# A change to a kernel

A Trainium2 kernel in raw Bass. Each change is traced through the code before it is run; then its result is given, and at the end why.

## The inputs

From the reference program:

~~~python
D_MODEL = 1024
BATCH = 1
SEQ = 512
DEPTH = 2
GRID_W = 64
CTX_LEN = 256
N_MIXERS = 2
N_HEADS = 16
HEAD_DIM = D_MODEL // N_HEADS
NA_KH = 8
NA_KW = 16
SWA_KV_HEADS = 4
SWA_GROUP = N_HEADS // SWA_KV_HEADS
SWA_WINDOW = 128
SWA_BLOCK = 128
D_FF = 4 * D_MODEL
ROPE_BASE = 10000.0
NORM_EPS = 1e-6
NEG_INF = -1e30
N_NA_LAYERS = (DEPTH + 1) // 2
N_SWA_LAYERS = DEPTH // 2
EPS = 1e-6
DA_HEADS = 8
DA_QK_DIM = 64
DA_V_DIM = 2 * DA_QK_DIM
DA_WIDTH = DA_HEADS * DA_V_DIM
Q_BLOCK = 128
ML_HEADS = 4
ML_QK_DIM = 128
ML_V_DIM = 256
ML_WIDTH = ML_HEADS * ML_V_DIM
ML_CHUNK = 128
CONV_WIDTH = 4
SG_GROUPS = 8
SG_CHUNK = 128
SG_WIDTH = 2 * D_MODEL
SG_GROUP_DIM = SG_WIDTH // SG_GROUPS
EVEN_SIZES = (
    DA_HEADS * 2 * DA_QK_DIM,
    DA_HEADS * 2 * DA_QK_DIM,
    DA_WIDTH,
    DA_WIDTH,
    2 * ML_HEADS * ML_QK_DIM,
    ML_WIDTH,
    ML_HEADS,
    ML_HEADS,
    ML_WIDTH,
    ML_WIDTH,
)
EVEN_IN = sum(EVEN_SIZES)
ODD_SIZES = (SG_WIDTH, SG_WIDTH, SG_WIDTH)
def setup_inputs(seed=0):
    out = dict(first_inputs(seed))
    for name, value in second_inputs(seed + 1).items():
        if name != "x":
            out[name + "_2"] = value
    return out
def setup_inputs(seed=0):
    import zlib
    import numpy as np
    out = dict(_drawn_inputs(seed))
    spreads = {}
    factors = {'g_mix': 8.0,
     'g_mlp': 2.837,
     'na_q_gain': 8.0,
     'na_k_gain': 8.0,
     'na_rpb': 8.0,
     'swa_q_gain': 8.0,
     'swa_k_gain': 8.0,
     'swa_sink': 8.0,
     'l0_b_igate_2': 64.0,
     'l0_conv_b_2': 28.59,
     'l0_lambda_q1_2': 18.622,
     'l0_lambda_k1_2': 3.608,
     'l0_lambda_q2_2': 3.496,
     'l0_lambda_k2_2': 200.0,
     'l1_sg_norm_g_2': 29.44,
     'l0_pre_g_2': 3.869,
     'l0_b_fgate_2': 3.567,
     'l0_da_head_g_2': 8.0,
     'l0_ml_head_g_2': 8.0,
     'l0_post_g_2': 6.79,
     'l1_pre_g_2': 4.105,
     'l1_b_spatial_2': 7.535,
     'l1_post_g_2': 7.058}
    for name, (base, spread) in spreads.items():
        noise = np.random.default_rng([zlib.crc32(name.encode()), seed]).standard_normal(out[name].shape)
        drawn = base * np.exp(spread * noise) if base else spread * noise
        out[name] = __import__('jax').numpy.asarray(drawn.astype(out[name].dtype))
    for name, factor in factors.items():
        out[name] = (out[name] * factor).astype(out[name].dtype)
    return out
~~~

## The kernel

This version passes the check below. Parts that the changes do not touch are left out, as marked.

~~~python
from contextlib import ExitStack
import numpy as np
import concourse.bass as bass
from concourse import mybir
ALU = mybir.AluOpType
ACT = mybir.ActivationFunctionType
F32 = mybir.dt.float32
F32R = mybir.dt.float32r
AX_X = mybir.AxisListType.X
P = 128
DM = 1024
KT = DM // P
LAT = 512
# ... lines 14 to 53 left out
        self.sem, self.base = sem, CREDIT
    def plan(self, before=(), body=(), rounds=0, after=()):
# ... lines 56 to 60 left out
    def at(self, name, i=None, back=0):
        before, body, after = self.parts
        if name in before:
            return self.base + before.index(name) + 1
        if name in after:
            return self.base + len(before) + len(body) * self.rounds + after.index(name) + 1
        const = self.base + len(before) + body.index(name) + 1 - back * len(body)
        return i * len(body) + const
    def so_far(self, i=None):
        before, body, _ = self.parts
# ... lines 71 to 83 left out
        before, body, _ = self.parts
# ... lines 85 to 110 left out
def allocate(nc, ctx):
# ... lines 112 to 116 left out
    m.sem = sem
# ... lines 118 to 141 left out
    m.out_done = sem("out_done")
# ... lines 143 to 162 left out
def prefetch_loop(sp, m, rounds, widths, last=0):
# ... lines 164 to 642 left out
        m, at = self.m, self.step
# ... lines 644 to 1161 left out
    def __init__(self, sem, base=0):
        self.sem, self.base = sem, base
    def at(self, n):
        return self.sem, self.base + n
# ... lines 1166 to 1168 left out
        self.count = len(self.banks)
# ... lines 1170 to 1204 left out
        after = Stats(m, (qkn[:, 0, 0, :], qkn[:, 0, 1, :]), qkn[:, 1, 0, :], m.rstd[:, :])
        def count(name):
            return Count(m.sem("na_" + name))
# ... lines 1208 to 1230 left out
        for n, at in ((3, (1, 3)), (4, (7,)), (5, (9,)), (6, (12,)), (7, (14,)), (8, (17,)), (9, (19,)), (10, (22,)),
                      (11, (24,)), (12, (27,)), (13, (29,)), (14, (32, 33)), (15, (35, 37))):
# ... lines 1233 to 1842 left out
        after = late_stats(m)
        def count(name):
            return Count(m.sem("swa_" + name))
# ... lines 1846 to 2415 left out
        def count(name):
            return Count(m.sem("diff_" + name))
# ... lines 2418 to 2921 left out
        def count(name):
            return Count(m.sem("ml_" + name))
# ... lines 2924 to 3483 left out
                        pe.wait_ge(*lin.before(n))
                        for a in range(2):
                            r = slice(2 * a, 2 * a + 2)
                            ins = mm3(pe, lin.out(n), wh[:, a, c], wl[:, a, c], yh[i % 2][:, r, :], yl[i % 2][:, r, :], a == 0,
                                      a == 1)
                        ins.then_inc(lin_done.sem)
                project_half("qk", 0, 0, ("q", 0))
                project_half("qk", 0, 1, ("k", 0))
                gates()
                values(0, 0)
                values(0, 1)
                for i in range(H):
                    project_half("o", i, 0, ("o", i, 0))
                    project_half("o", i, 1, ("o", i, 1))
                    keys_turned(i)
                    if i == 0:
                        gate_columns()
                    rows(i)
                    project_half("z", i, 0, ("z", i, 0))
                    updates(i)
                    if i + 1 < H:
                        project_half("z", i, 1, ("z", i, 1))
                        outputs(i)
                    else:
                        outputs(i)
                        project_half("z", i, 1, ("z", i, 1))
                    if i and i + 1 < H:
                        project_out(i - 1)
                        sums(i)
                    if i + 1 == H:
                        project_out(i - 1, range(3))
                        sums(i)
                        project_out(i - 1, range(3, KT))
                    if i + 1 < H:
                        project_half("qk", i + 1, 0, ("q", i + 1))
                        project_half("qk", i + 1, 1, ("k", i + 1))
                        if i == 0:
                            sums(i)
                        values(i + 1, 0)
                        values(i + 1, 1)
                project_out(H - 1)
                n = use["post",]
                pe.wait_ge(*lin.before(n))
                post.sum(pe, [(lin.out(n), lambda t: t)])
                pe.wait_ge(*lin.before(n + 1))
                keep_busy(pe, m, lin.out(n + 1), 2)
        for s in range(2):
            m.spent(f"chunk_in{s}", 16 * len(range(2 + s, len(fills), 2)))
        for name in ("chunk_hi", "chunk_lo"):
            m.spent(name, len(fills) - 1)
        m.spent("lin_done", len(order) - 1)
        for b in range(8):
            m.spent(f"lin_free{b}", len(range(b, len(order) - 1, 8)))
        for name, n in (("small", 48), ("squared", H), ("rooted", H), ("z_act", 2 * H), ("y_done", H), ("y_high", H)):
            m.spent(name, n)
    finish_stage(m, 5 * H, 0)
    return post, coming
def odd_stage(nc, m, post0, first_fills, out):
    NC, G, GD, PRE = LAT // P, 8, 256, N_ADA + 3 * PAIRS + 32 + 3 * KV_HEADS + 32 + 24 + 20
    with ExitStack() as ctx:
        sb = scratch(nc, ctx, m)
        v, rv = sb("v", [P, NC, G * GD]), sb("rstd_v", [P, NC])
        part, total = sb("part", [P, G, NC]), sb("total", [P, NC])
        rstd = sb("rstd", [P, LAT])
        staged = sb("staged", [P, NC, GD])
        gu, sz, y = sb("gelu_u", [P, 2, LAT]), sb("silu_z", [P, 2, LAT]), sb("y", [P, 2, LAT])
        zs, rc = sb("z_scaled", [P, 2, LAT]), sb("rstd_columns", [P, NC])
        wm, bsp = sb("w_spatial_sb", [P, G, P]), sb("b_spatial_sb", [P, G * P])
        keep = sb("keep", [P, P])
        sq = [v[:, k // 2, (2 + k % 2) * LAT:(3 + k % 2) * LAT] for k in range(KT)]
        yh, yl = ([t[:, 4 * n:4 * n + 4, LAT:TOK] for n in range(2)] for t in (m.uh, m.ul))
        y4 = y[:, :, :].rearrange("p j (a n) -> p (j a) n", a=2)
        post1 = late_stats(m)
        def count(name):
            return Count(m.sem("odd_" + name))
        small_in, chunk_in = m.shared("small"), [m.shared("chunk_in0"), m.shared("chunk_in1")]
        chunk_hi, chunk_lo = m.shared("chunk_hi"), m.shared("chunk_lo")
        lin_done, lin_free = m.shared("lin_done"), [m.shared(f"lin_free{n}") for n in range(8)]
        squared, rooted, z_act, y_done, y_high = (m.shared(n) for n in ("squared", "rooted", "z_act", "y_done", "y_high"))
        post_y, post_h, high_u, low_u, staged_done, gated, y_low = (
# ... lines 3564 to 3569 stand in the diff
            fills += [("u", i), ("z", i)] + ([("wo", i - 1)] if i else [])
        fills += [("wo", G - 1)]
        fill = {f: n for n, f in enumerate(fills)}
        index = {"v": lambda g: g, "u": lambda i: G + 3 * i, "z": lambda i: G + 3 * i + 1, "wo": lambda i: G + 3 * i + 2}
        order = [("v", 0, c) for c in range(NC)] + [("sum",), ("columns",)]
        order += [("v", h, c) for h in range(1, G // 2) for c in range(NC)]
        for i in range(G):
            order += [(x, i, j) for x in "uxz" for j in range(2)]
            order += [("wo", i - 1, k) for k in range(KT)] if i else []
        order += [("wo", G - 1, k) for k in range(KT)] + [("last",)]
        use = {x: n for n, x in enumerate(order)}
        def used(n):
            kind, i = fills[n]
            if kind == "v":
                return lin.ready(use["v", i // 2, NC - 1]) if i % 2 else half_read.at(i // 2 + 1)
            return lin.ready(use[kind, i, {"u": 1, "z": 1, "wo": KT - 1}[kind]])
        def landed(n):
            return chunk_in[n % 2].at(16 * sum(2 if fills[x][0] == "v" else 1 for x in range(2 + n % 2, n + 1, 2)))
        def lower(n):
            return chunk_lo.at(n - 1)
        with nc.Block() as block:
            @block.sync
            def _(sp):
                sp.dma_start(wm[:, :, :], m.in_wsp.rearrange("g s t -> s g t")).then_inc(small_in.sem, 16)
                sp.dma_start(bsp[:, :], m.in_bsp).then_inc(small_in.sem, 16)
                sp.dma_start(keep[:, :], m.in_cst[:, CST["keep"][0]:CST["keep"][1]]).then_inc(small_in.sem, 16)
                for n in range(2, len(fills)):
                    kind, i = fills[n]
                    if n == 3:
                        sp.wait_ge(*first_fills.lo.at(2))
                    if n >= 4:
                        sp.wait_ge(*lower(n - 2))
                    if kind == "v":
                        for cols, src in value_loads(m, PRE + i // 2 * 2, i % 2):
                            sp.dma_start(m.raw[:, n % 2, cols], src).then_inc(chunk_in[n % 2].sem, 16)
# ... lines 3605 to 3614 stand in the diff
                for k in range(1, 6):
                    if k > 1:
                        pool.wait_ge(*sq_added.at(k - 1))
                    pool.tensor_tensor(sq[0], sq[0], sq[k], ALU.add).then_inc(sq_added.sem)
                for n in range(2, len(fills)):
                    s = n % 2
# ... lines 3621 to 3626 stand in the diff
                    if n >= len(fills):
                        return
                    s = n % 2
                    act.wait_ge(*landed(n))
                    act.wait_ge(*used(n - 2))
                    act.activation(m.wh[:, s, :], m.raw[:, s, :], ACT.Copy).then_inc(chunk_hi.sem)
                for k in range(KT):
                    act.wait_ge(*post_h.at(k + 1))
                    act.activation(m.uh[:, k, 0:LAT], m.h[:, k, 0:LAT], ACT.Copy,
                                   scale=col(m, "pre1")[:, k:k + 1]).then_inc(high_u.sem)
                    act.activation(sq[k], m.h[:, k, 0:LAT], ACT.Square).then_inc(squared.sem)
                    if k == 5:
                        high(2)
                high(3)
                act.wait_ge(*lin.ready(use["sum",]))
                act.activation(rstd[:, :], lin.out(use["sum",]), ACT.Ln, bias=m.misc[:, 0:1],
                               scale=1.0 / DM).then_inc(lin.free[use["sum",] % 8].sem)
                act.wait_ge(*lin.read(use["sum",]))
                act.activation(rstd[:, :], rstd[:, :], ACT.Exp, scale=-0.5).then_inc(rooted.sem)
                act.preload_act_table_set(GELU_SET)
                act.wait_ge(*lin.read(use["columns",]))
                for h in range(G // 2):
                    if h:
                        high(2 * h + 2)
                    for c in range(NC):
                        n = use["v", h, c]
                        act.wait_ge(*lin.ready(n))
                        act.activation(v[:, c, 2 * h * GD:2 * (h + 1) * GD], lin.out(n), ACT.Gelu_apprx_tanh,
                                       scale=rc[:, c:c + 1]).then_inc(lin.free[n % 8].sem)
                    if h:
                        high(2 * h + 3)
                    for c in range(NC):
                        act.wait_ge(*lin.read(use["v", h, c]))
                    for g in (2 * h, 2 * h + 1):
                        if g:
                            act.wait_ge(*squared.at(KT + g))
                        for c in range(NC):
                            ins = act.activation(staged[:, c, :], v[:, c, g * GD:g * GD + GD], ACT.Square,
                                                 accum_out=part[:, g, c:c + 1])
                        ins.then_inc(squared.sem)
                act.preload_act_table_set(EXP_SET)
                act.wait_ge(*staged_done.at(1))
                act.activation(rv[:, :], total[:, :], ACT.Ln, bias=m.misc[:, 0:1],
                               scale=1.0 / (G * GD)).then_inc(rooted.sem)
                act.wait_ge(*rooted.at(2))
                act.activation(rv[:, :], rv[:, :], ACT.Exp, scale=-0.5).then_inc(rooted.sem)
                act.preload_act_table_set(GELU_SET)
                for i in range(G):
                    for j in range(2):
                        act.wait_ge(*lin.read(use["u", i, j]))
                        act.activation(gu[:, j, :], gu[:, j, :], ACT.Gelu_apprx_tanh).then_inc(u_gelu.sem)
                    high(fill["u", i] + 2)
                    for j in range(2):
                        act.wait_ge(*lin.read(use["z", i, j]))
                        if i:
                            act.wait_ge(*y_done.at(2 * i + j - 1))
                        act.activation(sz[:, j, :], zs[:, j, :], ACT.Tanh, scale=0.5).then_inc(z_act.sem)
                    high(fill["z", i] + 2)
                    act.wait_ge(*y_done.at(2 * i + 2))
                    act.activation(yh[i % 2], y4, ACT.Copy).then_inc(y_high.sem)
                    if i:
                        act.wait_ge(*used(fill["wo", i - 1]))
                        high(fill["wo", i - 1] + 2)
                act.preload_act_table_set(EXP_SET)
                for k in range(KT):
                    act.wait_ge(*lin.read(use["wo", G - 1, k]))
                    post1.square(act, k, quarters(m.y[:, k, :]))
                post1.root(act, quarters(lin.out(use["last",])))
            @block.vector
            def _(dve):
                def post(stats, gain, at):
                    dve.wait_ge(*stats.rooted())
                    for k in range(KT + 1):
                        if k < KT:
# ... lines 3701 to 3707 stand in the diff
                def add_post(stats, gain):
                    def split_low(k):
                        dve.wait_ge(*high_u.at(k + 1))
                        dve.scalar_tensor_tensor(out=m.ul[:, k, 0:LAT], in0=m.h[:, k, 0:LAT],
                                                 scalar=col(m, "pre1")[:, k:k + 1],
                                                 in1=m.uh[:, k, 0:LAT].bitcast(F32), op0=ALU.mult,
                                                 op1=ALU.subtract).then_inc(low_u.sem)
                    dve.wait_ge(*stats.rooted())
                    for k in range(KT + 1):
                        if k < KT:
                            t = quarters(m.y[:, k, :])
                            dve.scalar_tensor_tensor(out=t, in0=t, scalar=col(m, gain)[:, k:k + 1], in1=stats.rstd,
                                                     op0=ALU.mult, op1=ALU.mult).then_inc(post_y.sem)
                            dve.wait_ge(*post_y.at(k + 1))
                            h = m.h[:, k, 0:LAT]
                            dve.tensor_tensor(h, h, m.y[:, k, :], ALU.add).then_inc(post_h.sem)
                        if k:
                            split_low(k - 1)
                        if 1 <= k < 5:
                            first_fills.low_quarter(dve, 1, k - 1)
                def u_by_rstd(i):
                    if i:
                        dve.wait_ge(*gated.at(i))
                    for j in range(2):
                        n = use["u", i, j]
                        dve.wait_ge(*lin.ready(n))
                        dve.tensor_tensor(gu[:, j, :], lin.out(n), rstd[:, :], ALU.mult).then_inc(lin.free[n % 8].sem)
                def z_by_rstd(i, j):
                    n = use["z", i, j]
                    if i:
                        dve.wait_ge(*z_gated.at(2 * i + j - 1))
                    dve.wait_ge(*lin.ready(n))
                    dve.tensor_tensor(zs[:, j, :], lin.out(n), rstd[:, :], ALU.mult).then_inc(lin.free[n % 8].sem)
                def stage(i):
                    if i:
                        dve.wait_ge(*lin.ready(use["x", i - 1, 1]))
                    for c in range(NC):
                        ins = dve.tensor_scalar(staged[:, c, :], v[:, c, i * GD:i * GD + GD], rv[:, c:c + 1], None,
                                                ALU.mult)
                    ins.then_inc(staged_done.sem)
                def spatial(i):
                    if i:
                        dve.wait_ge(*y_low.at(i))
                    for j in range(2):
                        n = use["x", i, j]
                        dve.wait_ge(*lin.ready(n))
                        dve.scalar_tensor_tensor(
                            out=y[:, j, :].rearrange("p (c t) -> p c t", c=NC),
                            in0=lin.out(n).rearrange("p (c t) -> p c t", c=NC),
                            scalar=col(m, "sg")[:, 2 * i + j:2 * i + j + 1],
                            in1=bsp[:, i * P:i * P + P][:, None, :].broadcast_to([P, NC, P]),
                            op0=ALU.mult, op1=ALU.add).then_inc(lin.free[n % 8].sem)
                    for j in range(2):
                        dve.wait_ge(*lin.read(use["x", i, j]))
                        dve.wait_ge(*u_gelu.at(2 * i + j + 1))
                    dve.tensor_tensor(y[:, :, :], y[:, :, :], gu[:, :, :], ALU.mult).then_inc(gated.sem)
                def gate(i):
                    for j in range(2):
                        dve.wait_ge(*z_act.at(2 * i + j + 1))
                        dve.scalar_tensor_tensor(out=sz[:, j, :], in0=sz[:, j, :], scalar=1.0, in1=zs[:, j, :],
                                                 op0=ALU.add, op1=ALU.mult).then_inc(z_gated.sem)
                        dve.wait_ge(*z_gated.at(2 * i + j + 1))
                        dve.wait_ge(*gated.at(i + 1))
                        dve.scalar_tensor_tensor(out=y[:, j, :], in0=sz[:, j, :], scalar=0.5, in1=y[:, j, :],
                                                 op0=ALU.mult, op1=ALU.mult).then_inc(y_done.sem)
                def add(i, k):
                    n = use["wo", i, k]
                    dve.wait_ge(*lin.ready(n))
                    if i:
                        ins = dve.tensor_tensor(m.y[:, k, :], lin.out(n), m.y[:, k, :], ALU.add)
                    else:
                        ins = dve.tensor_copy(m.y[:, k, :], lin.out(n))
                    ins.then_inc(lin.free[n % 8].sem)
                def low(i):
                    dve.wait_ge(*y_high.at(i + 1))
                    dve.tensor_tensor(yl[i % 2], y4, yh[i % 2].bitcast(F32), ALU.subtract).then_inc(y_low.sem)
                add_post(post0, "post0")
                dve.wait_ge(*lin.ready(use["columns",]))
                dve.tensor_copy(rc[:, :], lin.out(use["columns",]).rearrange("p (c n) -> p c n", c=NC)[:, :, 0]).then_inc(
                    lin.free[use["columns",] % 8].sem)
# ... lines 3788 to 4050 left out
    for at, cols in ((0, w[:, 0:4]), (32, w[:, 4:8])):
# ... lines 4052 to 4071 left out
~~~

## The check

Each version is built for the chip and then run in the instruction-level simulator with its race detector on. The run must end, and the outputs must be finite and agree with the reference within bounds. A version can fail by a data race, a semaphore race, a deadlock, NaN or inf, wrong values, a read of memory that it has not written, or a refusal by the build. The simulator fills memory that was never written with NaN and refuses most reads of bytes that still belong to an earlier tile. The race detector takes semaphore waits and drains, with what follows from them, as order. Queue order serves between TensorE's matmuls and transposes, except in the row-tile case below; on another engine it does not order a compute instruction's write after an earlier compute instruction's read, whatever the distance. It also counts as data races, when nothing orders them, two engines on one PSUM bank and 32-partition quadrant, reads included; two matmuls from different row tiles of one tiling mode into one bank and quadrant; and two Pool instructions in which different Q7 cores both read or both write the same 16 partitions, the cores being counted from each operand's start partition. A wait on an engine's compute instruction covers its earlier compute instructions. Most reads of SBUF or PSUM bytes last written under another tensor's name are refused, padding included.

## Change 1, to the kernel above

~~~diff
--- before.py
+++ after.py
@@ -3564,6 +3564,8 @@
             count(n) for n in ("post_y", "post_h", "high_u", "low_u", "staged", "gated", "y_low"))
         sq_added, u_gelu, z_gated = (m.shared(n) for n in PER_UNIT[0:3])
         half_read = Count(m.vec_in, 16)
+        resid_out, summed_out = count("resid_out"), count("summed_out")
+        SUMMED = 5
         lin = Linear(m, range(8), lin_done, lin_free)
         fills = [("v", x) for x in range(G)]
         for i in range(G):
@@ -3605,10 +3607,15 @@
                     else:
                         sp.dma_start(m.raw[:, n % 2, :], m.stream[PRE + index[kind](i)]).then_inc(
                             chunk_in[n % 2].sem, 16)
-                for k in range(KT):
-                    sp.wait_ge(*post_h.at(KT + k + 1))
+                    if n == 4:
+                        for k in range(SUMMED):
+                            sp.wait_ge(*post_h.at(k + 1))
+                            sp.dma_start(out[:, k, :], m.h[:, k, 0:LAT]).then_inc(resid_out.sem, 16)
+                for k in range(SUMMED, KT):
+                    sp.wait_ge(*post_h.at(k + KT - SUMMED + 1))
                     sp.dma_start(out[:, k, :], m.h[:, k, 0:LAT]).then_inc(m.out_done, 16)
-                sp.wait_ge(m.out_done, 16 * KT)
+                sp.wait_ge(*summed_out.at(16 * SUMMED))
+                sp.wait_ge(m.out_done, 16 * (KT - SUMMED))
             @block.gpsimd
             def _(pool):
                 pool.wait_ge(*squared.at(6))
@@ -3621,6 +3628,10 @@
                     pool.wait_ge(*chunk_hi.at(n - 1))
                     low_part(pool, m, s).then_inc(chunk_lo.sem)
                 post1.add(pool)
+                pool.wait_ge(*resid_out.at(16 * SUMMED))
+                for k in range(SUMMED):
+                    pool.wait_ge(*post_y.at(KT + k + 1))
+                    pool.dma_start(out[:, k, :], m.y[:, k, :], accum_op=ALU.add).then_inc(summed_out.sem, 16)
             @block.scalar
             def _(act):
                 def high(n):
@@ -3701,7 +3712,7 @@
                             t = quarters(m.y[:, k, :])
                             dve.scalar_tensor_tensor(out=t, in0=t, scalar=col(m, gain)[:, k:k + 1], in1=stats.rstd,
                                                      op0=ALU.mult, op1=ALU.mult).then_inc(post_y.sem)
-                        if k:
+                        if k > SUMMED:
                             dve.wait_ge(*post_y.at(at + k))
                             h = m.h[:, k - 1, 0:LAT]
                             dve.tensor_tensor(h, h, m.y[:, k - 1, :], ALU.add).then_inc(post_h.sem)
~~~

### Trace

1. The hunks in order.
- Setup: adds counts `resid_out` and `summed_out`, and `SUMMED = 5`.
- Sync: at `n == 4`, five DMAs send `m.h[:, k, 0:LAT]`, k = 0..4, to `out[:, k, :]` on `resid_out`. The tail loop shrinks to k = 5..7, with `post_h.at(k + KT - SUMMED + 1)`. The closing waits become `summed_out` 80 and `out_done` 48.
- Pool: after `post1.add(pool)`, a wait on `resid_out` 80, then five accumulating DMAs of `m.y[:, k, :]` onto `out[:, k, :]`, each behind `post_y.at(KT + k + 1)`.
- Vector: in `post`, the add into `m.h` runs under `if k > SUMMED` instead of `if k`.

2. Counts on `post_h`. `add_post` increments it once per k, 8 in all, so value k+1 means h[k] holds the first residual sum. In `post`, k runs 0..8, and `k > 5` leaves k = 6, 7, 8, which update h[5], h[6], h[7] and bring the count to 9, 10, 11. The sync tail waits at k=5: 5+8-5+1 = 9; k=6: 10; k=7: 11. Each matches its own tile. The highest wait, 11, equals the last increment.

3. Counts on `post_y`. `add_post` gives 8 and `post` gives 8 more, total 16. The Vector wait is `post_y.at(at + k)`. The call of `post` is in left-out lines; the earlier final waits `post_h.at(KT + k + 1)` need it to be the second user, so `at` is 8. At k=6 the wait is 14, that is y[5] scaled, and the add reads `m.y[:, 5, :]`. At k=8 it is 16. The STT at k=6 (y[6]) is issued before the wait for 14, so no wait exceeds what is issued. Pool waits 9..13, matching y[0]..y[4].

4. Does removing the Vector waits for k = 1..5 unguard anything? Each removed wait stood before its own add, which is removed too. The remaining STTs touch separate tiles y[k] in place and read `stats.rstd` and the gain column, both ordered by `stats.rooted()` or older. The next wait, `post_y.at(14)`, covers the Vector instructions up to the STT at k=5. Closed.

5. Can the sync queue hang at `n == 4`? Before that load, `sp.wait_ge(*lower(n - 2))` is `chunk_lo.at(1)`. That increment is Pool's low part of n=2, behind `chunk_hi.at(1)`. This comes from ACT's `high(2)`, called at k == 5 after `post_h.at(6)`. So post_h is already at least 6 when sync passes, and the waits 1..5 are met on arrival. The loads for n = 2, 3, 4 are all issued before the new block, and n = 5 follows without any dependence on the new DMAs landing. No cycle arises. The new `if n == 4` is outside the `if kind == "v"` branch, and the fill list is far longer than 5, so it runs exactly once.

6. Is `m.h[:, 0:5, 0:LAT]` written after the early DMA read? The printed writers are `add_post`, whose tile k is complete at post_h k+1, and `post`, which now touches only tiles 5..7. ACT's Copy and Square and the Vector `split_low` only read h. The old final add needed h to survive through the stage, so no stage work overwrote it. No write follows the DMA reads, and none is needed.

7. Order on DRAM. The early plain writes and the later read-modify-writes hit the same bytes of `out[:, 0:5, :]`. The Trainium skill's "DMA: Bandwidth & Descriptors" page warns that an accumulate is unprotected against another access and that one queue gives no order, so a full completion wait is required. Pool has it: `pool.wait_ge(*resid_out.at(16 * SUMMED))` = 80, the sum of all five DMAs at 16 each. Although five DMAs share one semaphore, only the full total is awaited, so partial fills cannot satisfy it. The accumulates use five disjoint k slices, each element named once, so they do not meet each other. Sync's direct writes to k = 5..7 are disjoint as well.

8. Does `m.y[:, k, :]` stay still while the accumulate reads it? `post` writes y[k] once, and that STT is what increments post_y to 9+k. Later STTs write other tiles. The ACT squares of m.y came before `stats.rooted()`. Nothing printed writes y[k] afterwards; the left-out Vector tail is untouched by the diff. The source was fully written by `add` and the scaling.

9. Does Pool's position create a cycle? `post1.add(pool)` precedes the new waits, so the sum, the root and then `post` can proceed. `resid_out` needs only sync at n=4, which precedes sync's later loads. Sync's last wait on `summed_out` is after all its loads and its three direct stores. Pool needs post_y 13, which needs the root and nothing from sync's tail. The chain is acyclic.

10. Legality. The same skill page ties accumulation during DMA to the GpSimd software path, which is the issuing engine here, and forbids a cast. Vector adds `m.y` into `m.h` and both are used unbitcast; their declarations are left out, so equality of dtype with `out` is not printed for m.y. The 0:LAT width is 512 on both sides. Each DMA has 128 contiguous rows, so descriptors are few. No SBUF or PSUM is added. Two more semaphores are allocated; their total cannot be formed from the printed lines.

11. Values. For k < 5, out = (h + first post) + y scaled by the second post, the same fp32 sum as the removed add. For k ≥ 5 nothing changes. The y being accumulated is after scaling, because of the post_y waits.

12. Completion. Sync waits for 80 on `summed_out`, five accumulates, and 48 on `out_done`, three stores. The residual stores are covered through Pool's wait. No DMA is left in flight, and no wait has a value that a partial mix of transfers can meet.

13. Forecast. The riskiest new access is the accumulate onto `out[:, k, :]` over the earlier plain store, and it is closed by `pool.wait_ge(*resid_out.at(16 * SUMMED))`. The source side is closed by `post_y.at(KT + k + 1)`. The residue is in unseen declarations: the dtype of m.y and the semaphore total. The printed lines point to a pass.

Verdict before the run: it passes the check (chance of passing: 84 in 100).

### Result

The version passed the check. It also gave the right result on a Trainium2 chip.

## Why change 1 passed

A near version failed with a semaphore race:

~~~text
SemaphoreRace: SP (I-18123) increments semaphore 116:out_done from 80 to 96 and is not ordered after Pool (I-20969)'s wait for it >= 80, which can be met by Pool (I-18308) (incremented it to 16), Pool (I-18310) (incremented it to 32), Pool (I-18312) (incremented it to 48), Pool (I-18314) (incremented it to 64), Pool (I-18316) (incremented it to 80) and also by Pool (I-18310) (incremented it to 32), Pool (I-18312) (incremented it to 48), Pool (I-18314) (incremented it to 64), Pool (I-18316) (incremented it to 80) and this update: on hardware the wait may pass after either.
~~~

From that version to this one:

~~~diff
--- before.py
+++ after.py
@@ -3565,5 +3565,5 @@
         sq_added, u_gelu, z_gated = (m.shared(n) for n in PER_UNIT[0:3])
         half_read = Count(m.vec_in, 16)
-        resid_out = count("resid_out")
+        resid_out, summed_out = count("resid_out"), count("summed_out")
         SUMMED = 5
         lin = Linear(m, range(8), lin_done, lin_free)
@@ -3615,6 +3615,6 @@
                     sp.wait_ge(*post_h.at(k + KT - SUMMED + 1))
                     sp.dma_start(out[:, k, :], m.h[:, k, 0:LAT]).then_inc(m.out_done, 16)
-                sp.wait_ge(*resid_out.at(16 * SUMMED))
-                sp.wait_ge(m.out_done, 16 * KT)
+                sp.wait_ge(*summed_out.at(16 * SUMMED))
+                sp.wait_ge(m.out_done, 16 * (KT - SUMMED))
             @block.gpsimd
             def _(pool):
@@ -3632,5 +3632,5 @@
                 for k in range(SUMMED):
                     pool.wait_ge(*post_y.at(KT + k + 1))
-                    pool.dma_start(out[:, k, :], m.y[:, k, :], accum_op=ALU.add).then_inc(m.out_done, 16)
+                    pool.dma_start(out[:, k, :], m.y[:, k, :], accum_op=ALU.add).then_inc(summed_out.sem, 16)
             @block.scalar
             def _(act):
~~~

The five residual tiles reach `out` by two kinds of DMA: a plain store from SP, then an accumulate from Pool. The "DMA: Bandwidth & Descriptors" skill page says an accumulate is unprotected beside another access to the same bytes and that a shared queue does not order it after an earlier write. The full wait `pool.wait_ge(*resid_out.at(16 * SUMMED))`, 80 for five stores, supplies the order. The source is held by `post_y.at(KT + k + 1)`, 9 to 13.

The break that a run shows is in the completion counts. The near version put Pool's five accumulates and SP's three stores on `m.out_done`, 128 in all. The message names Pool's wait for at least 80 there: Pool's five DMAs can meet it, or four of them plus one SP store, so it does not prove that all five landed. No line of Pool's printed section waits on `m.out_done`.

The deciding rule is the message's: an increment that a wait did not count, and that can also meet it in place of one that it counted, must be ordered after the wait or after the increments that it counted. Here the accumulates increment only `summed_out`, awaited at 80, and SP's three stores of k = 5..7 only `m.out_done`, awaited at `16 * (KT - SUMMED)`, 48. Each total has one issuer and is awaited whole. Removing the `resid_out` wait on Pool was not run.

The trace in hindsight. The forecast was right, and the cause was reached. Step 7 decided the data side with the full wait of 80 before the accumulates; step 12 decided the counting side with 80 on `summed_out` and 48 on `out_done`, though it did not name the mixing of issuers that the near version shows. Recounted against the code: `post_h` waits 9, 10, 11; `post_y` waits 14 to 16 on Vector and 9 to 13 on Pool; `chunk_lo` 1 behind `post_h` 6. One remark is false: step 10 says that the skill page forbids a cast, but the page allows a cast during DMA on the GpSimd path, which issues these accumulates, and refuses it only on the SP and ACT paths. The verdict does not rest on it. Step 3 inferred `at` as 8 from a left-out call, and step 8 rested partly on the left-out Vector tail. The pass settles step 10's doubts on the dtype of `m.y` and the semaphore total.

To carry over. When a change moves some DMAs of an output to another issuing engine, check that each awaited total on a semaphore can be met only by the transfers it stands for. Also check that an accumulate waits for the full count of the plain stores to the same bytes.
